# A change to a kernel

A Trainium2 kernel in Tile for eight cores. Each change is traced through the code before it is run; then its result is given, and at the end why.

## The inputs

From the reference program:

~~~python
D_MODEL = 1024
BATCH = 1
SEQ = 512
DEPTH = 1
CHUNK = 64
EPS = 1e-6
LRU_WIDTH = D_MODEL
LRU_BLOCKS = 16
LRU_BLOCK = LRU_WIDTH // LRU_BLOCKS
CONV_WIDTH = 4
LRU_C = 8.0
N_Q_HEADS = 16
N_KV_HEADS = 4
HEAD_DIM = 64
Q_GROUP = N_Q_HEADS // N_KV_HEADS
ATTN_WIDTH = N_Q_HEADS * HEAD_DIM
KV_WIDTH = N_KV_HEADS * HEAD_DIM
WINDOW = 128
WINDOW_CHUNKS = WINDOW // CHUNK
ROPE_THETA = 500000.0
ROPE_DIM = HEAD_DIM // 4
PEER_HEADS = 8
N_KEYS = 128
N_EXPERTS = N_KEYS * N_KEYS
PEER_QDIM = 256
PEER_HALF = PEER_QDIM // 2
PEER_TOPK = 16
PEER_TOKEN_BLOCK = 128
IN_SPLITS = [LRU_WIDTH, LRU_WIDTH, ATTN_WIDTH, KV_WIDTH, KV_WIDTH, D_MODEL, D_MODEL]
IN_COLS = sum(IN_SPLITS)
IN_OFFSETS = [int(o) for o in np.cumsum(IN_SPLITS)[:-1]]
kernel_name = "hybrid_rglru_swa_peer_block"
_drawn_inputs = setup_float32
def setup_float32(seed: int = 0) -> dict:
    key = jax.random.key(0)
    ks = jax.random.split(key, 24)
    f32 = jnp.float32
    L = DEPTH
    def nrm(k, shape, scale):
        return jax.random.normal(k, shape, f32) * scale
    a0 = jax.random.uniform(ks[10], (L, LRU_WIDTH), f32, 0.9, 0.999)
    return {
        "x": nrm(ks[0], (BATCH, SEQ, D_MODEL), 1.0),
        "norm_mix_g": 1.0 + nrm(ks[1], (L, D_MODEL), 0.02),
        "w_in": nrm(ks[2], (L, D_MODEL, IN_COLS), D_MODEL ** -0.5),
        "b_in": nrm(ks[3], (L, IN_COLS), 0.02),
        "conv_w": nrm(ks[4], (L, CONV_WIDTH, LRU_WIDTH), CONV_WIDTH ** -0.5),
        "conv_b": nrm(ks[5], (L, LRU_WIDTH), 0.02),
        "w_rg": nrm(ks[6], (L, LRU_BLOCKS, LRU_BLOCK, LRU_BLOCK), LRU_BLOCK ** -0.5),
        "b_rg": nrm(ks[7], (L, LRU_BLOCKS, LRU_BLOCK), 0.02),
        "w_ig": nrm(ks[8], (L, LRU_BLOCKS, LRU_BLOCK, LRU_BLOCK), LRU_BLOCK ** -0.5),
        "b_ig": nrm(ks[9], (L, LRU_BLOCKS, LRU_BLOCK), 0.02),
        "lru_L": jnp.log(a0) - jnp.log1p(-a0),
        "q_norm_g": 1.0 + nrm(ks[11], (L, HEAD_DIM), 0.02),
        "k_norm_g": 1.0 + nrm(ks[12], (L, HEAD_DIM), 0.02),
        "attn_sinks": nrm(ks[13], (L, N_Q_HEADS), 0.5),
        "w_o_lru": nrm(ks[14], (L, LRU_WIDTH, D_MODEL), LRU_WIDTH ** -0.5),
        "w_o_attn": nrm(ks[15], (L, ATTN_WIDTH, D_MODEL), ATTN_WIDTH ** -0.5),
        "w_out": nrm(ks[16], (L, D_MODEL, D_MODEL), D_MODEL ** -0.5),
        "norm_ffn_g": 1.0 + nrm(ks[17], (L, D_MODEL), 0.02),
        "peer_w_q": nrm(ks[18], (L, D_MODEL, PEER_HEADS * PEER_QDIM), D_MODEL ** -0.5),
        "peer_b_q": nrm(ks[19], (L, PEER_HEADS * PEER_QDIM), 0.02),
        "peer_sub_keys": nrm(ks[20], (L, PEER_HEADS, 2, N_KEYS, PEER_HALF), PEER_HALF ** -0.5),
        "peer_u": nrm(ks[21], (L, N_EXPERTS, D_MODEL), D_MODEL ** -0.5),
        "peer_v": nrm(ks[22], (L, N_EXPERTS, D_MODEL), 0.5),
    }
def setup_float32(seed=0):
    import zlib
    import numpy as np
    out = dict(_drawn_inputs(seed))
    spreads = {}
    factors = {'b_rg': 19.624, 'b_ig': 16.038, 'q_norm_g': 5.186, 'k_norm_g': 5.924, 'attn_sinks': 8.0}
    for name, (base, spread) in spreads.items():
        noise = np.random.default_rng([zlib.crc32(name.encode()), seed]).standard_normal(out[name].shape)
        drawn = base * np.exp(spread * noise) if base else spread * noise
        out[name] = __import__('jax').numpy.asarray(drawn.astype(out[name].dtype))
    for name, factor in factors.items():
        out[name] = (out[name] * factor).astype(out[name].dtype)
    return out
def setup_inputs():
    return {k: jnp.asarray(v).astype(jnp.bfloat16) for k, v in setup_float32(0).items()}
~~~

## The kernel

This version passes the check below. Lines that stand in the diff are not repeated here, as marked.

~~~python
import numpy as np
import ml_dtypes
from contextlib import ExitStack
import concourse.bass as bass
import concourse.tile as tile
from concourse import mybir
BF = mybir.dt.bfloat16
F32 = mybir.dt.float32
I32 = mybir.dt.int32
U16 = mybir.dt.uint16
ALU = mybir.AluOpType
AF = mybir.ActivationFunctionType
AX = mybir.AxisListType.X
ET = mybir.EngineType
EPS = 1e-6
ALL8 = ("core_a", "core_b", "hbm")
GROUPS = [list(range(8))]
SYNC = mybir.DependencyInfo(mybir.DependencyClass.Sync, mybir.DependencyReason.DATA)
def input_shard_spec():
    return {
        "conv_w": (None, None, ALL8),
        "conv_b": (None, ALL8),
        "w_rg": (None, ALL8, None, None),
        "b_rg": (None, ALL8, None),
        "w_ig": (None, ALL8, None, None),
        "b_ig": (None, ALL8, None),
        "lru_L": (None, ALL8),
        "attn_sinks": (None, ALL8),
        "peer_w_q": (None, None, ALL8),
        "peer_b_q": (None, ALL8),
        "peer_sub_keys": (None, ALL8, None, None, None),
        "peer_u": (None, ALL8, None),
        "peer_v": (None, ALL8, None),
    }
def _constants():
    pos = np.arange(512, dtype=np.float32)
    inv = np.float32(500000.0) ** (-np.arange(0, 16, 2, dtype=np.float32) / np.float32(16))
    ang = pos[:, None] * inv[None, :].astype(np.float32)
    cos, sin = np.cos(ang).T.astype(np.float32), np.sin(ang).T.astype(np.float32)
    cs = np.zeros((16, 2, 512), np.float32)
    cs[0:8, 0], cs[8:16, 0] = cos, cos
    cs[0:8, 1], cs[8:16, 1] = -sin, sin
    pt = np.zeros((128, 128), np.float32)
    blk = np.zeros((128, 128), np.float32)
    for h in (0, 64):
        blk[h:h + 64, h:h + 64] = 1.0
# ... lines 47 to 63 stand in the diff
    def exchange(dst, src, **kw):
        red = "reduce" in kw
        with tc.collective(replica_groups=GROUPS, shared_outs=[dst], shared_ins=[src] if red else [], sems=1) as cc:
            (r,) = cc.sems
            inc = cc.remote_dma_broadcast_einops(dst, src, remote_sem=r, **kw)
            cc.wait_inc(r, inc, acquire=[dst], acquire_for_writing=[src] if red else [])
    with ExitStack() as es:
        P0 = es.enter_context(tc.sbuf_pool(name="p0", bufs=1))
        PS = es.enter_context(tc.psum_pool(name="psum", bufs=8))
# ... lines 73 to 79 stand in the diff
        keysF = P0.tile([128, 2, 128], F32, name="keysF")
        wq = P0.tile([128, 8, 256], BF, name="wq")
# ... lines 82 to 88 stand in the diff
        v.memset(epsc[:, 0:1], EPS)
        v.memset(epsc[:, 1:2], 1e-30)
        v.memset(epsc[:, 2:3], 1.0)
        eps_b, tiny_b, one_b = epsc[:, 0:1], epsc[:, 1:2], epsc[:, 2:3]
        FR = ExitStack()
        PF = FR.enter_context(tc.sbuf_pool(name="front", bufs=1))
        PW = FR.enter_context(tc.sbuf_pool(name="wmix", bufs=1))
# ... lines 96 to 104 stand in the diff
        wrg = PF.tile([128, 2, 128], BF, name="wrg")
        sinkb = PF.tile([128, 1], BF, name="sinkb")
        sink = PF.tile([128, 1], F32, name="sink")
        wol = PW.tile([128, 8, 1024], BF, name="wol")
        woa = PW.tile([128, 8, 1024], BF, name="woa")
        wout = PW.tile([128, 8, 1024], BF, name="wout")
# ... lines 111 to 162 stand in the diff
        gp.dma_start(out=rows[6:7, :], in_=ins["b_ig"].rearrange("o b e -> o (b e)"))
        gp.dma_start(out=rows[7:8, :], in_=ins["lru_L"][:, :])
        for j in range(2):
            gp.dma_start(out=rows[8:9, j * 64:(j + 1) * 64], in_=ins["q_norm_g"][:, :])
# ... lines 167 to 172 stand in the diff
        for h in range(2):
            gp.dma_start(out=sinkb[h * 64:(h + 1) * 64, :], in_=ins["attn_sinks"][:, h:h + 1].to_broadcast([64, 1]))
        gm = PF.tile([128, 8], F32, name="gm")
        hb = PF.tile([128, 12], F32, name="hb")
        gs = PF.tile([128, 2], F32, name="gs")
        Ct = PF.tile([128, 2, 512], F32, name="Ct")
        Pq = PF.tile([128, 2, 128], F32, name="Pq")
        lnr = PF.tile([128, 512], F32, name="lnr")
        rbc = PF.tile([128, 512], F32, name="rbc")
        rmsr = PF.tile([1, 512], BF, name="rmsr")
        qk = PF.tile([128, 2, 512], F32, name="qk")
        qks = PF.tile([128, 2, 512], BF, name="qks")
        rsq = PF.tile([128, 2, 512], F32, name="rsq")
        qn = PF.tile([128, 512], F32, name="qn")
        kn = PF.tile([128, 576], F32, name="kn")
        vT = PF.tile([64, 576], BF, name="vT")
        P = PF.tile([128, 8, 128], BF, name="P")
        PT = PF.tile([128, 8, 128], BF, name="PT")
        vw = PF.tile([128, 8, 64], BF, name="vw")
        mx = PF.tile([128, 8], F32, name="mx")
        nmx = PF.tile([128, 8], F32, name="nmx")
        den = PF.tile([128, 8], F32, name="den")
        esk = PF.tile([128, 8], F32, name="esk")
        rec = PF.tile([128, 8], F32, name="rec")
        lx = PF.tile([128, 515], F32, name="lx")
        xc = PF.tile([128, 512], F32, name="xc")
        xcb = PF.tile([128, 512], BF, name="xcb")
        thr_ = PF.tile([128, 512], F32, name="th_r")
        thi = PF.tile([128, 512], F32, name="th_i")
# ... lines 202 to 207 stand in the diff
        ysL = P0.tile([128, 8, 3, 64], BF, name="ysL")
        yrL = P0.tile([128, 8, 3, 64], BF, name="yrL")
# ... lines 210 to 251 stand in the diff
        sc.activation(hb[:, 2:3], hb[:, 2:3], AF.Exp, scale=-1.0)
        sc.activation(hb[:, 2:3], hb[:, 2:3], AF.Ln, bias=one_b)
        v.tensor_scalar(hb[:, 3:4], vec[:, 7:8], 0.0, None, ALU.min)
        v.tensor_tensor(hb[:, 4:5], hb[:, 3:4], hb[:, 2:3], ALU.subtract)
        v.tensor_scalar(hb[:, 5:6], hb[:, 4:5], 4.0, None, ALU.mult)
        v.tensor_scalar(hb[:, 6:7], hb[:, 4:5], -4.0, None, ALU.mult)
        hb_rg, hb_ig, ls4, nls4 = hb[:, 0:1], hb[:, 1:2], hb[:, 5:6], hb[:, 6:7]
        v.memset(hb[:, 8:9], float(0.5 * np.log(0.5)))
        lnh = hb[:, 8:9]
        v.tensor_copy(sink[:], sinkb[:])
        v.tensor_scalar(gs[:, 0:1], vec[:, 8:9], 0.125, None, ALU.mult)
        v.tensor_copy(gs[:, 1:2], vec[:, 9:10])
        for j in range(2):
            gp.tensor_scalar(Pq[:, j, :], pmat, gs[:, j:j + 1], None, ALU.mult)
# ... lines 266 to 298 stand in the diff
            v.tensor_tensor(t2[:], p_r[j][:], St, ALU.mult)
# ... lines 300 to 323 stand in the diff
            for h in range(2):
                hp = slice(h * 64, (h + 1) * 64)
                pe.matmul(S[n // 4][hp, (n % 4) * 128:(n % 4 + 1) * 128], qn[hp, n * 64:(n + 1) * 64], kn[hp, n * 64:n * 64 + 128], start=True, stop=True)
        v.memset(S[0][:, 0:64], -1e30)
        p_vt = ps(BF, 1024)
        for n in range(8):
            pe.transpose(p_vt[:, n * 64:(n + 1) * 64], vT[:, n * 64:n * 64 + 128], ident[0:64, 0:64])
        for hf in range(2):
# ... lines 332 to 337 stand in the diff
            sc.activation(esk[:, cs], nmx[:, cs], AF.Exp, bias=sink[:, 0:1])
            v.tensor_tensor(den[:, cs], den[:, cs], esk[:, cs], ALU.add)
            v.reciprocal(rec[:, cs], den[:, cs])
            v.tensor_tensor(P[:, cs, :], P[:, cs, :], rec[:, cs].unsqueeze(2).to_broadcast([128, 4, 128]), ALU.mult)
# ... lines 342 to 355 stand in the diff
            for m in range(4):
                pe.transpose(p_t[:, m * 128:(m + 1) * 128], P[:, hf * 4 + m, :], ident)
            v.tensor_copy(PT[:, hf * 4:hf * 4 + 4, :].rearrange("p a b -> p (a b)"), p_t[:, 0:512])
        for n in range(8):
            for h in range(2):
# ... lines 361 to 367 stand in the diff
        exchange(yrA[:], ysA[:], rearrange="R p S f -> S p R f")
        f3 = lambda t: t[:].rearrange("p (a b) -> p a b", a=8)
        m1 = P0.tile([128, 8, 64], F32, name="m1")
        m2 = P0.tile([128, 8, 64], F32, name="m2")
        mg = P0.tile([128, 8, 64], BF, name="mg")
        hsq = P0.tile([128, 8, 64], BF, name="hsq")
        rh = P0.tile([128, 64], F32, name="rh")
# ... lines 375 to 390 stand in the diff
        p_hs = ps()
        for k in range(8):
            pe.matmul(p_hs[:, 0:64], ones, hsq[:, k, :], start=(k == 0), stop=(k == 7))
        sc.activation(rh[:], p_hs[:, 0:64], AF.Ln, scale=1.0 / 1024, bias=eps_b)
        sc.activation(rh[:], rh[:], AF.Exp, scale=-0.5)
# ... lines 396 to 420 stand in the diff
            p_qq = ps()
            for k in range(8):
# ... lines 423 to 428 stand in the diff
        for bk in range(2):
            p_sc = ps()
            for b in range(4):
                tt, j = bk * 2 + b // 2, b % 2
                pe.matmul(p_sc[:, b * 128:(b + 1) * 128], q2[:, j, tt * 128:(tt + 1) * 128], keysF[:, j, :], start=True, stop=True)
            v.scalar_tensor_tensor(enc[:, bk * 4:(bk + 1) * 4, :].bitcast(I32), p_sc[:].rearrange("p (a b) -> p a b", a=4).bitcast(I32), -128,
                                   iota_lo[:].unsqueeze(1).to_broadcast([128, 4, 128]), ALU.bitwise_and, ALU.bitwise_or)
            for b in range(bk * 4, bk * 4 + 4):
# ... lines 437 to 449 stand in the diff
        idxf = PB.tile([128, 8, 16], F32, name="idxf")
        code1 = PB.tile([128, 4, 16], F32, name="code1")
        v.tensor_scalar(idxi[:], top[:].bitcast(I32), 127, None, ALU.bitwise_and)
        v.tensor_copy(idxf[:], idxi[:])
        s4 = top[:].rearrange("p (h a) k -> p h a k", a=2)
        i4 = idxf[:].rearrange("p (h a) k -> p h a k", a=2)
        v.tensor_scalar(code1[:], i4[:, :, 0, :], 128.0, 8192.0, ALU.mult, ALU.add)
        cand = PB.tile([128, 4, NC], F32, name="cand")
        ctmp = PB.tile([128, 4, NC], F32, name="ctmp")
        codes = PB.tile([128, 4, NC], F32, name="codes")
        off = 0
        for a0, na, nb in SEGS:
            w = na * nb
            for dst, A_, B_ in ((cand, s4[:, :, 0, :], s4[:, :, 1, :]), (codes, code1[:], i4[:, :, 1, :])):
                if nb == 1:
                    v.tensor_tensor(dst[:, :, off:off + w], A_[:, :, a0:a0 + na], B_[:, :, 0:1].to_broadcast([128, 4, na]), ALU.add)
                elif na == 1:
                    v.tensor_tensor(dst[:, :, off:off + w], A_[:, :, a0:a0 + 1].to_broadcast([128, 4, nb]), B_[:, :, 0:nb], ALU.add)
                else:
                    v.tensor_tensor(dst[:, :, off:off + w].rearrange("p h (a b) -> p h a b", a=na),
                                    A_[:, :, a0:a0 + na].unsqueeze(3).to_broadcast([128, 4, na, nb]),
                                    B_[:, :, 0:nb].unsqueeze(2).to_broadcast([128, 4, na, nb]), ALU.add)
            off += w
        best = PB.tile([128, 4, 16], F32, name="best")
        for h in range(4):
            v.max(best[:, h, 0:8], cand[:, h, :])
            v.match_replace(ctmp[:, h, :], best[:, h, 0:8], cand[:, h, :], -3e38)
            v.max(best[:, h, 8:16], ctmp[:, h, :])
        ex = PB.tile([128, 4, NC], F32, name="ex")
        sel = PB.tile([128, 4, NC], F32, name="sel")
        zz = PB.tile([128, 4], F32, name="zz")
        word = PB.tile([128, 4, NC], I32, name="word")
        wb = word[:].bitcast(BF).rearrange("p h (c two) -> p h c two", two=2)
        wu = word[:].bitcast(U16).rearrange("p h (c two) -> p h c two", two=2)
# ... lines 484 to 490 stand in the diff
        v.reciprocal(zz[:], zz[:])
        v.tensor_tensor(wb[:, :, :, 0], ex[:], bc(zz[:].unsqueeze(2)), ALU.mult)
        w16 = PB.tile([128, 4, 16], F32, name="w16")
        wf = word[:].bitcast(F32)
        for h in range(4):
            v.max(w16[:, h, 0:8], wf[:, h, :])
            v.match_replace(ctmp[:, h, :], w16[:, h, 0:8], wf[:, h, :], -1.0)
            v.max(w16[:, h, 8:16], ctmp[:, h, :])
        w16b = w16[:].rearrange("p h k -> p (h k)").bitcast(BF).rearrange("p (c two) -> p c two", two=2)
        w16u = w16[:].rearrange("p h k -> p (h k)").bitcast(U16).rearrange("p (c two) -> p c two", two=2)
        eid = PB.tile([128, 3, 64], U16, name="eid")
        slot = PB.tile([128, 3, 64], BF, name="slot")
        v.tensor_scalar(eid[:, 0, :], w16u[:, :, 1], 8192.0, None, ALU.subtract)
        v.tensor_scalar(eid[:, 1, :], eid[:, 0, :], 7, None, ALU.logical_shift_right)
        v.tensor_scalar(eid[:, 2, :], eid[:, 0, :], 127, None, ALU.bitwise_and)
        v.tensor_copy(slot[:, 0, :], w16b[:, :, 0])
        v.tensor_copy(slot[:, 1:3, :], eid[:, 1:3, :])
        sS = PB.tile([16, 8, 3, 64], BF, name="sS")
        sT = PB.tile([128, 3, 64], BF, name="sT")
        for c in range(3):
            p_sl = ps(BF, 1024)
            for tt in range(4):
# ... lines 513 to 520 stand in the diff
            OI = PP.tile([128, 128, 16], BF, tag="OI", name="OI")
            bt = lambda r: sT[:, r, tk].unsqueeze(1).to_broadcast([128, 128, 16])
# ... lines 523 to 561 stand in the diff
~~~

## The check

Each version is built for the chip and then run in the instruction-level simulator with its race detector on. The run must end, and the outputs must be finite and agree with the reference within bounds. A version can fail by a data race, a semaphore race, a deadlock, NaN or inf, wrong values, a read of memory that it has not written, or a refusal by the build. The simulator fills memory that was never written with NaN and refuses most reads of bytes that still belong to an earlier tile. Tile gives a tile its slot at its first write; tiles of one tag take their slots in the order in which the code first writes them, while other ready work may be reordered; a deadlock over slots is found when the kernel is built.

## Change 1, to the kernel above

~~~diff
--- before.py
+++ after.py
@@ -47,17 +47,21 @@
         for m in range(8):
             pt[h + m + 8, h + m] = 1.0
             pt[h + m, h + m + 8] = 1.0
-    own = (np.arange(128)[:, None] // 16 == np.arange(8)[None, :]).astype(np.float32)
-    f = np.concatenate([pt, np.eye(128, dtype=np.float32), own], axis=1)
+    f = np.concatenate([pt, np.eye(128, dtype=np.float32)], axis=1)
+    sel = np.zeros((8, 64, 4, 128), ml_dtypes.bfloat16)
+    for r in range(8):
+        for t in range(64):
+            sel[r, t, t // 16, r * 16 + t % 16] = 1.0
     b = np.concatenate([np.eye(128), blk, np.ones((128, 128))], axis=1).astype(ml_dtypes.bfloat16)
-    return cs, np.ascontiguousarray(f), np.ascontiguousarray(b)
+    return cs, np.ascontiguousarray(f), np.ascontiguousarray(b), sel.reshape(8 * 64, 512)
 def kernel(tc, ins, outs):
     nc = tc.nc
     v, sc, gp, pe, sy = nc.vector, nc.scalar, nc.gpsimd, nc.tensor, nc.sync
     out = outs[0]
-    cs_np, cf_np, cb_np = _constants()
+    cs_np, cf_np, cb_np, sel_np = _constants()
     cs_d = nc.inline_tensor(cs_np, name="cs_tab")
     cf_d = nc.inline_tensor(cf_np, name="cf_tab")
+    sel_d = nc.inline_tensor(sel_np, name="sel_tab")
     cb_d = nc.inline_tensor(cb_np, name="cb_tab")
     def after(a, b):
         tc.add_manual_dep(a.ins, b.ins.name, SYNC, reason="order")
@@ -73,7 +77,7 @@
         def ps(dt=F32, n=512):
             return PS.tile([128, n], dt, tag="mm", name="mm")
         cb = P0.tile([128, 384], BF, name="cb")
-        cf = P0.tile([128, 264], F32, name="cf")
+        cf = P0.tile([128, 256], F32, name="cf")
         vec = P0.tile([128, 32], F32, name="vec")
         UTa = P0.tile([128, 8, 1024], BF, name="UTa")
         keysT = P0.tile([128, 2, 128], BF, name="keysT")
@@ -82,7 +86,7 @@
         iota_lo = P0.tile([128, 128], I32, name="iota_lo")
         xown = P0.tile([128, 8, 64], F32, name="xown")
         hT = P0.tile([128, 8, 64], F32, name="hT")
-        own = P0.tile([128, 1], F32, name="own")
+        selo = P0.tile([64, 4, 128], BF, name="selo")
         ident, onesblk, ones = cb[:, 0:128], cb[:, 128:256], cb[:, 256:384]
         pmat, identF = cf[:, 0:128], cf[:, 128:256]
         epsc = P0.tile([128, 4], F32, name="epsc")
@@ -96,9 +100,10 @@
         rows = PF.tile([28, 128], BF, name="rows")
         rowg = PF.tile([8, 128], BF, name="rowg")
         xT = PF.tile([128, 8, 512], BF, name="xT")
-        wA = PF.tile([128, 8, 768], BF, name="wA")
-        wH = PF.tile([128, 8, 832], BF, name="wH")
-        wL = PF.tile([128, 8, 256], BF, name="wL")
+        warm = PF.tile([128, 512], BF, name="warm")
+        wA = PF.tile([128, 8, 832], BF, name="wA")
+        xh = PF.tile([128, 8, 512], BF, name="xh")
+        xl = PF.tile([128, 8, 512], BF, name="xl")
         sqx = PF.tile([128, 8, 512], BF, name="sqx")
         tab = PF.tile([128, 2, 512], F32, name="tab")
         brow = PF.tile([1, 832], BF, name="brow")
@@ -111,52 +116,48 @@
         x = ins["x"][0]
         w_in = ins["w_in"][0].rearrange("(k p) c -> p k c", p=128)
         b_in = ins["b_in"]
+        v.memset(warm[:], 0.0)
         gp.memset(tab[:, 0, :], 1.0)
         gp.memset(tab[:, 1, :], 0.0)
         gp.memset(wrg[:], 0.0)
-        gp.iota(iota_lo[:], [[1, 128]], base=0, channel_multiplier=0)
         with tc.manual_schedule(engines={ET.SP}):
             sy.dma_start(out=rowg[:], in_=ins["norm_mix_g"][0].rearrange("(k p) -> k p", p=128))
             sy.dma_start(out=cb[:], in_=cb_d[:, :])
-            for k in range(4):
-                sy.dma_start_transpose(out=xT[:, k, :], in_=x[:, k * 128:(k + 1) * 128])
+            sy.dma_start_transpose(out=xT[:, 0:4, :], in_=x[:, 0:512])
             pid = sy.partition_id()
             kvc = sy.snap(pid // 2)
             def load_w(lo, n, col):
                 sy.dma_start(out=wA[:, :, lo:lo + n], in_=w_in[:, :, bass.ds(col, n)])
-            load_w(256, 128, pid * 128)
-            for k in range(4, 8):
-                sy.dma_start_transpose(out=xT[:, k, :], in_=x[:, k * 128:(k + 1) * 128])
+            def load_b(lo, n, col):
+                sy.dma_start(out=brow[0:1, lo:lo + n], in_=b_in[:, bass.ds(col, n)])
             load_w(0, 128, pid * 128 + 2048)
             load_w(128, 64, kvc * 64 + 3072)
-            sy.dma_start(out=brow[0:1, 320:448], in_=b_in[:, bass.ds(pid * 128, 128)])
-            sy.dma_start(out=brow[0:1, 0:128], in_=b_in[:, bass.ds(pid * 128 + 2048, 128)])
-            for j in range(2):
-                sy.dma_start(out=brow[0:1, 128 + 64 * j:192 + 64 * j], in_=b_in[:, bass.ds(kvc * 64 + 3072, 64)])
+            sy.dma_start_transpose(out=xT[:, 4:8, :], in_=x[:, 512:1024])
+            load_w(320, 128, pid * 128)
+            load_b(0, 128, pid * 128 + 2048)
+            load_b(128, 64, kvc * 64 + 3072)
+            load_b(192, 64, kvc * 64 + 3072)
+            load_b(320, 128, pid * 128)
             sy.dma_start(out=cf[:], in_=cf_d[:, :])
-            load_w(384, 128, pid * 128 + 1024)
-            sy.dma_start(out=brow[0:1, 448:576], in_=b_in[:, bass.ds(pid * 128 + 1024, 128)])
-            load_w(192, 64, kvc * 64 + 3328)
-            sy.dma_start(out=brow[0:1, 256:320], in_=b_in[:, bass.ds(kvc * 64 + 3328, 64)])
-            load_w(512, 128, pid * 128 + 3584)
-            sy.dma_start(out=brow[0:1, 576:704], in_=b_in[:, bass.ds(pid * 128 + 3584, 128)])
-            load_w(640, 128, pid * 128 + 4608)
-            sy.dma_start(out=brow[0:1, 704:832], in_=b_in[:, bass.ds(pid * 128 + 4608, 128)])
-            sy.dma_start_transpose(out=keysT[:].rearrange("p a b -> p (a b)"), in_=ins["peer_sub_keys"][0].rearrange("h a k d -> (h a k) d"))
-            for k in range(8):
-                sy.dma_start_transpose(out=UTa[:, k, :], in_=ins["peer_u"][0, 0:1024, k * 128:(k + 1) * 128])
-            chain = []
+            sy.dma_start(out=selo[:].rearrange("p c r -> p (c r)"), in_=sel_d[bass.ds(pid * 64, 64), :])
+            load_w(256, 64, kvc * 64 + 3328)
+            load_w(448, 128, pid * 128 + 1024)
+            load_w(576, 128, pid * 128 + 3584)
+            load_w(704, 128, pid * 128 + 4608)
+            load_b(256, 64, kvc * 64 + 3328)
+            load_b(448, 128, pid * 128 + 1024)
+            load_b(576, 128, pid * 128 + 3584)
+            load_b(704, 128, pid * 128 + 4608)
+            chain = [sy.dma_start_transpose(out=keysT[:].rearrange("p a b -> p (a b)"), in_=ins["peer_sub_keys"][0].rearrange("h a k d -> (h a k) d"))]
             for wt, nm in ((wol, "w_o_lru"), (woa, "w_o_attn"), (wout, "w_out")):
                 src = ins[nm][0].rearrange("(k p) c -> p k c", p=128)
                 for q in range(4):
                     d = sy.dma_start(out=wt[:, q * 2:(q + 1) * 2, :], in_=src[:, q * 2:(q + 1) * 2, :])
-                    if len(chain) >= 2:
-                        after(d, chain[-2])
+                    if len(chain) >= 3:
+                        after(d, chain[-3])
                     chain.append(d)
             d = sy.dma_start(out=wq[:], in_=ins["peer_w_q"][0].rearrange("(k p) c -> p k c", p=128))
-            after(d, chain[-2])
-        for h in (0, 64):
-            gp.dma_start(out=tab[h:h + 16, :, :], in_=cs_d[:, :, :])
+            after(d, chain[-3])
         gp.dma_start(out=rows[0:4, :], in_=ins["conv_w"][0])
         gp.dma_start(out=rows[4:5, :], in_=ins["conv_b"][:, :])
         gp.dma_start(out=rows[5:6, :], in_=ins["b_rg"].rearrange("o b e -> o (b e)"))
@@ -167,6 +168,8 @@
             gp.dma_start(out=rows[9:10, j * 64:(j + 1) * 64], in_=ins["k_norm_g"][:, :])
         gp.dma_start(out=rows[10:18, :], in_=ins["norm_ffn_g"][0].rearrange("(k p) -> k p", p=128))
         gp.dma_start(out=rows[18:20, :], in_=ins["peer_b_q"][0].rearrange("(k p) -> k p", p=128))
+        for h in (0, 64):
+            gp.dma_start(out=tab[h:h + 16, :, :], in_=cs_d[:, :, :])
         for n, wname in enumerate(("w_rg", "w_ig")):
             for b in range(2):
                 gp.dma_start(out=wrg[b * 64:(b + 1) * 64, n, b * 64:(b + 1) * 64], in_=ins[wname][0, b])
@@ -202,6 +205,8 @@
         TT = PF.tile([128, 512], F32, name="TT")
         l1 = PF.tile([128, 512], F32, name="l1")
         lg = PF.tile([128, 512], F32, name="lg")
+        lgu = PF.tile([128, 512], F32, name="lgu")
+        lgt = PF.tile([128, 512], F32, name="lgt")
         gt = [PF.tile([128, 512], F32, name=f"gt{j}") for j in range(2)]
         ysA = P0.tile([128, 8, 64], BF, name="ysA")
         yrA = P0.tile([128, 8, 64], BF, name="yrA")
@@ -210,42 +215,50 @@
         gp.memset(kn[:, 0:64], 0.0)
         gp.memset(vT[:, 0:64], 0.0)
         gp.memset(lx[:, 0:3], 0.0)
+        gp.iota(iota_lo[:], [[1, 128]], base=0, channel_multiplier=0)
         vpid = nc.vector.partition_id()
-        ORD = ExitStack()
-        ORD.enter_context(tc.manual_schedule(engines={ET.Activation, ET.PE}))
+        es.enter_context(tc.manual_schedule(engines={ET.Activation, ET.PE}))
         sc.preload_act_table_set("natural_log_exp_and_others")
+        p_w = ps()
+        for n in range(8):
+            pe.matmul(p_w[:], warm[:, 0:128], warm[:], start=True, stop=True)
         p_g = ps(BF, 1024)
         pe.transpose(p_g[:, 0:8], rowg[:], ident[0:8, 0:8])
         v.tensor_copy(gm[:], p_g[:, 0:8])
         for k in range(8):
-            v.tensor_scalar(wH[:, k, 320:448], wA[:, k, 256:384], gm[:, k:k + 1], None, ALU.mult)
-        p_ss, p_x, p_q, p_k = ps(), ps(), ps(), ps()
-        for k in range(8):
-            if k % 3 == 2:
+            gk = gm[:, k:k + 1]
+            if k in (2, 5):
                 gp.tensor_tensor(sqx[:, k, :], xT[:, k, :], xT[:, k, :], ALU.mult)
             else:
                 sc.activation(sqx[:, k, :], xT[:, k, :], AF.Square)
-            pe.matmul(p_x[:], wH[:, k, 320:448], xT[:, k, :], start=(k == 0), stop=False)
-        for k in range(8):
-            gk = gm[:, k:k + 1]
-            v.tensor_scalar(wH[:, k, 0:128], wA[:, k, 0:128], gk, None, ALU.mult)
-            wk2 = wA[:, k, 128:192].unsqueeze(1).to_broadcast([128, 2, 64])
-            h2 = wH[:, k, 128:256].rearrange("p (a b) -> p a b", a=2)
-            v.tensor_scalar(h2, wk2, gk, None, ALU.mult)
-            v.scalar_tensor_tensor(wL[:, k, 0:128], wA[:, k, 0:128], gk, wH[:, k, 0:128], ALU.mult, ALU.subtract)
-            v.scalar_tensor_tensor(wL[:, k, 128:256].rearrange("p (a b) -> p a b", a=2), wk2, gk, h2, ALU.mult, ALU.subtract)
-        for k in range(8):
-            pe.matmul(p_ss[:], ones, sqx[:, k, :], start=(k == 0), stop=(k == 7))
+            if k % 2:
+                sc.activation(xh[:, k, :], xT[:, k, :], AF.Copy, scale=gk)
+            else:
+                v.tensor_scalar(xh[:, k, :], xT[:, k, :], gk, None, ALU.mult)
+            v.scalar_tensor_tensor(xl[:, k, :], xT[:, k, :], gk, xh[:, k, :], ALU.mult, ALU.subtract)
+        v.tensor_copy(wA[:, :, 192:256], wA[:, :, 128:192])
+        p_ss, p_x, p_q, p_k = ps(), ps(), ps(), ps()
+        for hf in range(2):
+            K = range(hf * 4, hf * 4 + 4)
+            for k in K:
+                pe.matmul(p_ss[:], ones, sqx[:, k, :], start=(k == 0), stop=(k == 7))
+            if hf:
+                for k in range(8):
+                    pe.matmul(p_x[:], wA[:, k, 320:448], xh[:, k, :], start=(k == 0), stop=False)
+            for xx in (xh, xl):
+                for k in K:
+                    pe.matmul(p_q[:], wA[:, k, 0:128], xx[:, k, :], start=(k == 0 and xx is xh), stop=False)
+                    pe.matmul(p_k[:], wA[:, k, 128:256], xx[:, k, :], start=(k == 0 and xx is xh), stop=False)
+                if hf and xx is xh:
+                    pe.matmul(p_x[:], brow[0:1, 320:448], rmsr[:], start=False, stop=True)
+        pe.matmul(p_q[:], brow[0:1, 0:128], rmsr[:], start=False, stop=True)
+        pe.matmul(p_k[:], brow[0:1, 128:256], rmsr[:], start=False, stop=True)
+        p_r = ps(BF, 1024)
+        pe.transpose(p_r[:, 0:20], rows[0:20, :], ident[0:20, 0:20])
+        v.tensor_copy(vec[:, 0:20], p_r[:, 0:20])
         sc.activation(lnr[:], p_ss[:], AF.Ln, scale=1.0 / 1024, bias=eps_b)
         sc.activation(rmsr[:], lnr[0:1, :], AF.Exp, scale=0.5)
         sc.activation(rbc[:], lnr[:], AF.Exp, scale=-0.5)
-        for k in range(8):
-            pe.matmul(p_q[:], wH[:, k, 0:128], xT[:, k, :], start=(k == 0), stop=False)
-            pe.matmul(p_k[:], wH[:, k, 128:256], xT[:, k, :], start=(k == 0), stop=False)
-        pe.matmul(p_x[:], brow[0:1, 320:448], rmsr[:], start=False, stop=True)
-        p_r = ps(BF, 1024)
-        pe.transpose(p_r[:, 0:20], rows[0:20, :], ident[0:20, 0:20])
-        v.tensor_copy(vec[:, 0:20], p_r[:, 0:20])
         cw, cbias, gffn, bq = vec[:, 0:4], vec[:, 4:5], vec[:, 10:18], vec[:, 18:20]
         v.tensor_scalar(hb[:, 0:2], vec[:, 5:7], 0.5, None, ALU.mult)
         sc.activation(hb[:, 2:3], vec[:, 7:8], AF.Abs)
@@ -266,33 +279,24 @@
             gp.tensor_scalar(Ct[:, j, :], tab[:, 0, :], gs[:, j:j + 1], None, ALU.mult)
         St = tab[:, 1, :]
         v.tensor_tensor(lx[:, 3:515], p_x[:], rbc[:], ALU.mult)
+        v.tensor_tensor(qk[:, 0, :], p_q[:], rbc[:], ALU.mult)
+        v.tensor_tensor(qk[:, 1, :], p_k[:], rbc[:], ALU.mult)
         v.tensor_scalar(xc[:], lx[:, 0:512], cw[:, 0:1], cbias, ALU.mult, ALU.add)
         for k in range(1, 4):
             v.scalar_tensor_tensor(xc[:], lx[:, k:k + 512], cw[:, k:k + 1], xc[:], ALU.mult, ALU.add)
         v.tensor_copy(xcb[:], xc[:])
-        for k in range(8):
-            pe.matmul(p_q[:], wL[:, k, 0:128], xT[:, k, :], start=False, stop=False)
-            pe.matmul(p_k[:], wL[:, k, 128:256], xT[:, k, :], start=False, stop=False)
-        pe.matmul(p_q[:], brow[0:1, 0:128], rmsr[:], start=False, stop=True)
-        pe.matmul(p_k[:], brow[0:1, 128:256], rmsr[:], start=False, stop=True)
+        p_s, p_r = [ps(), ps()], [ps(), ps()]
+        for j in range(2):
+            sc.activation(qks[:, j, :], qk[:, j, :], AF.Square)
+            pe.matmul(p_s[j][:], onesblk, qks[:, j, :], start=True, stop=True)
+        for j in range(2):
+            pe.matmul(p_r[j][:], Pq[:, j, :], qk[:, j, :], start=True, stop=True)
         p_rg, p_ig = ps(), ps()
         pe.matmul(p_rg[:], wrg[:, 0, :], xcb[:], start=True, stop=True)
         pe.matmul(p_ig[:], wrg[:, 1, :], xcb[:], start=True, stop=True)
-        sc.preload_act_table_set("gelu_apprx_tanh_and_others")
-        sc.activation(thr_[:], p_rg[:], AF.Tanh, scale=0.5, bias=hb_rg)
-        sc.activation(thi[:], p_ig[:], AF.Tanh, scale=0.5, bias=hb_ig)
-        sc.activation(TT[:], thr_[:], AF.Tanh, scale=nls4, bias=nls4)
-        sc.preload_act_table_set("natural_log_exp_and_others")
-        v.tensor_tensor(qk[:, 0, :], p_q[:], rbc[:], ALU.mult)
-        v.tensor_tensor(qk[:, 1, :], p_k[:], rbc[:], ALU.mult)
-        p_s, p_r = [None, None], [None, None]
-        for j in range(2):
-            sc.activation(qks[:, j, :], qk[:, j, :], AF.Square)
-            p_s[j], p_r[j] = ps(), ps()
-            pe.matmul(p_s[j][:], onesblk, qks[:, j, :], start=True, stop=True)
-            pe.matmul(p_r[j][:], Pq[:, j, :], qk[:, j, :], start=True, stop=True)
         for j in range(2):
             sc.activation(rsq[:, j, :], p_s[j][:], AF.Ln, scale=1.0 / 64, bias=eps_b)
+        for j in range(2):
             sc.activation(rsq[:, j, :], rsq[:, j, :], AF.Exp, scale=-0.5)
             gp.tensor_tensor(qk[:, j, :], qk[:, j, :], Ct[:, j, :], ALU.mult)
             t2 = PF.tile([128, 512], F32, name=f"t2{j}")
@@ -300,24 +304,28 @@
             v.tensor_tensor(qk[:, j, :], qk[:, j, :], t2[:], ALU.add)
             dst = qn[:] if j == 0 else kn[:, 64:576]
             v.tensor_tensor(dst, qk[:, j, :], rsq[:, j, :], ALU.mult)
-        for k in range(8):
-            v.tensor_scalar(wH[:, k, 256:320], wA[:, k, 192:256], gm[:, k:k + 1], None, ALU.mult)
-            v.tensor_scalar(wH[:, k, 448:832], wA[:, k, 384:768], gm[:, k:k + 1], None, ALU.mult)
+        sc.preload_act_table_set("exp_and_others")
+        sc.activation(thr_[:], p_rg[:], AF.Tanh, scale=0.5, bias=hb_rg)
+        sc.activation(TT[:], thr_[:], AF.Tanh, scale=nls4, bias=nls4)
+        sc.activation(thi[:], p_ig[:], AF.Tanh, scale=0.5, bias=hb_ig)
+        sc.activation(thr_[:], thr_[:], AF.Exp, scale=ls4, bias=ls4)
         def proj(lo, m):
             t = ps()
             for k in range(8):
-                pe.matmul(t[0:m, :], wH[:, k, lo:lo + m], xT[:, k, :], start=(k == 0), stop=False)
+                pe.matmul(t[0:m, :], wA[:, k, lo:lo + m], xh[:, k, :], start=(k == 0), stop=False)
             pe.matmul(t[0:m, :], brow[0:1, lo:lo + m], rmsr[:], start=False, stop=True)
             return t
         p_v = proj(256, 64)
         v.tensor_tensor(vT[:, 64:576], p_v[0:64, :], rbc[0:64, :], ALU.mult)
         p_lg = proj(448, 128)
         v.tensor_tensor(lg[:], p_lg[:], rbc[:], ALU.mult)
-        sc.activation(thr_[:], thr_[:], AF.Exp, scale=ls4, bias=ls4)
+        sc.activation(lgu[:], lg[:], AF.Square)
+        gp.tensor_scalar(lgu[:], lgu[:], 0.044715, 1.0, ALU.mult, ALU.add)
+        gp.tensor_tensor(lgu[:], lgu[:], lg[:], ALU.mult)
+        sc.preload_act_table_set("natural_log_exp_and_others")
         sc.activation(l1[:], TT[:], AF.Ln, bias=one_b)
         sc.activation(TT[:], TT[:], AF.Ln, bias=tiny_b)
         v.tensor_tensor(l1[:], TT[:], l1[:], ALU.subtract)
-        sc.activation(l1[:], l1[:], AF.Exp, scale=0.5, bias=lnh)
         v.scalar_tensor_tensor(xc[:], thi[:], 1.0, xc[:], ALU.add, ALU.mult)
         S = [ps(), ps()]
         for n in range(8):
@@ -332,6 +340,11 @@
             cs = slice(hf * 4, hf * 4 + 4)
             v.tensor_reduce(mx[:, cs], S[hf][:].rearrange("p (a b) -> p a b", a=4), AX, ALU.max)
             v.tensor_scalar(nmx[:, cs], mx[:, cs], sink[:, 0:1], -1.0, ALU.max, ALU.mult)
+        sc.preload_act_table_set("exp_and_others")
+        sc.activation(l1[:], l1[:], AF.Exp, scale=0.5, bias=lnh)
+        p_gt = [proj(576 + 128 * j, 128) for j in range(2)]
+        for hf in range(2):
+            cs = slice(hf * 4, hf * 4 + 4)
             for m in range(4):
                 n = hf * 4 + m
                 sc.activation(P[:, n, :], S[hf][:, m * 128:(m + 1) * 128], AF.Exp, bias=nmx[:, n:n + 1], accum_out=den[:, n:n + 1])
@@ -342,14 +355,14 @@
         v.tensor_copy(vw[:].rearrange("p a b -> p (a b)"), p_vt[:, 0:512])
         v.tensor_tensor(xc[:], xc[:], l1[:], ALU.mult)
         v.tensor_tensor_scan(l1[:], thr_[:], xc[:], 0.0, ALU.mult, ALU.add)
-        p_gt = [proj(576 + 128 * j, 128) for j in range(2)]
         for j in range(2):
             v.tensor_tensor(gt[j][:], p_gt[j][:], rbc[:], ALU.mult)
-        sc.preload_act_table_set("gelu_apprx_tanh_and_others")
-        sc.activation(lg[:], lg[:], AF.Gelu_apprx_tanh)
-        v.tensor_tensor(ysL[:, :, 0, :], l1[:].rearrange("p (a b) -> p a b", a=8), lg[:].rearrange("p (a b) -> p a b", a=8), ALU.mult)
-        for j in range(2):
-            sc.activation(ysL[:, :, 1 + j, :], gt[j][:].rearrange("p (a b) -> p a b", a=8), AF.Tanh, scale=0.5)
+        f8 = lambda t: t[:].rearrange("p (a b) -> p a b", a=8)
+        sc.activation(lgt[:], lgu[:], AF.Tanh, scale=0.7978845608028654)
+        for j in range(2):
+            sc.activation(ysL[:, :, 1 + j, :], f8(gt[j]), AF.Tanh, scale=0.5)
+        v.scalar_tensor_tensor(lg[:], lgt[:], 1.0, lg[:], ALU.add, ALU.mult)
+        v.scalar_tensor_tensor(ysL[:, :, 0, :], f8(l1), 0.5, f8(lg), ALU.mult, ALU.mult)
         p_y = ps()
         for hf in range(2):
             p_t = ps(BF, 1024)
@@ -361,7 +374,6 @@
                 pe.matmul(p_y[h * 64:(h + 1) * 64, n * 64:(n + 1) * 64], vw[:, n, :], PT[:, n, h * 64:(h + 1) * 64], start=True, stop=True)
         v.tensor_copy(ysA[:].rearrange("p a b -> p (a b)"), p_y[:])
         v.tensor_copy(xown[:], xT[:, :, bass.ds(vpid * 64, 64)])
-        v.tensor_copy(own[:], cf[:, bass.ds(vpid + 256, 1)])
         v.tensor_copy(keysF[:], keysT[:])
         fl = lambda t: t[:].rearrange("p s a t -> p s (a t)")
         exchange(fl(yrL), fl(ysL), rearrange="R p S f -> S p R f")
@@ -375,16 +387,22 @@
         hn = P0.tile([128, 8, 64], BF, name="hn")
         def mix(w, src):
             t = ps()
+            mm0 = None
             for n in range(8):
                 for k in range(8):
-                    pe.matmul(t[:, n * 64:(n + 1) * 64], w[:, k, n * 128:(n + 1) * 128], src(k), start=(k == 0), stop=(k == 7))
-            return t
-        p_ol = mix(wol, lambda k: yrL[:, k, 0, :])
+                    mm = pe.matmul(t[:, n * 64:(n + 1) * 64], w[:, k, n * 128:(n + 1) * 128], src(k), start=(k == 0), stop=(k == 7))
+                    mm0 = mm0 or mm
+            return t, mm0
+        p_ol, _ = mix(wol, lambda k: yrL[:, k, 0, :])
         v.scalar_tensor_tensor(m1[:], yrL[:, :, 1, :], 1.0, f3(p_ol), ALU.add, ALU.mult)
-        p_oa = mix(woa, lambda k: yrA[:, k, :])
+        p_oa, mma = mix(woa, lambda k: yrA[:, k, :])
+        usrc = ins["peer_u"][0]
+        for q in range(2):
+            d = sy.dma_start_transpose(out=UTa[:, q * 4:(q + 1) * 4, :], in_=usrc[0:1024, q * 512:(q + 1) * 512])
+            after(d, mma)
         v.scalar_tensor_tensor(m2[:], yrL[:, :, 2, :], 1.0, f3(p_oa), ALU.add, ALU.mult)
         v.tensor_tensor(mg[:], m1[:], m2[:], ALU.add)
-        p_h = mix(wout, lambda k: mg[:, k, :])
+        p_h, _ = mix(wout, lambda k: mg[:, k, :])
         v.scalar_tensor_tensor(hT[:], f3(p_h), 0.5, xown[:], ALU.mult, ALU.add)
         sc.preload_act_table_set("natural_log_exp_and_others")
         sc.activation(hsq[:], hT[:], AF.Square)
@@ -396,25 +414,28 @@
         v.tensor_tensor(m1[:], hT[:], gffn.unsqueeze(2).to_broadcast([128, 8, 64]), ALU.mult)
         v.tensor_tensor(hn[:], m1[:], rh[:].unsqueeze(1).to_broadcast([128, 8, 64]), ALU.mult)
         sc.preload_act_table_set("gelu_apprx_tanh_and_others")
-        ORD.close()
         FR.close()
         PB = es.enter_context(tc.sbuf_pool(name="back", bufs=1, reuse_waits="tile"))
+        PP = es.enter_context(tc.sbuf_pool(name="piece", bufs=2, reuse_waits="tile"))
         hnr = PB.tile([128, 8, 8, 64], BF, name="hnr")
         UTb = PB.tile([128, 8, 1024], BF, name="UTb")
         V = PB.tile([128, 16, 1024], BF, name="V")
         act = PB.tile([128, 16, 4, 128], BF, name="act")
-        hres = PB.tile([128, 4, 1024], F32, name="hres")
         iota_e = PB.tile([128, 128, 16], BF, name="iota_e")
+        hrow = PB.tile([64, 1024], BF, name="hrow")
         gp.iota(iota_e[:], [[1, 128], [0, 16]], base=0, channel_multiplier=0, allow_small_or_imprecise_dtypes=True)
         exchange(hnr[:].rearrange("p r k t -> p r (k t)"), hn[:].rearrange("p k t -> p (k t)"), repeat="R p f -> S p R f")
-        for c in range(4):
-            hrep = PB.tile([128, 8, 8, 16], F32, tag="hrep", name="hrep")
-            gp.tensor_copy(hrep[:], hT[:, :, c * 16:(c + 1) * 16].unsqueeze(2).to_broadcast([128, 8, 8, 16]))
-            for g in range(2):
-                p_ht = ps()
-                for k in range(4):
-                    pe.transpose(p_ht[:, k * 128:(k + 1) * 128], hrep[:, g * 4 + k].rearrange("p r t -> p (r t)"), identF)
-                sc.activation(hres[:, c, g * 512:(g + 1) * 512], p_ht[:], AF.Copy, scale=own[:, 0:1])
+        def u_tile(i):
+            p_a = ps()
+            U_, ii = (UTa, i) if i < 8 else (UTb, i - 8)
+            for k in range(8):
+                pe.matmul(p_a[:], U_[:, k, ii * 128:(ii + 1) * 128], hnr[:, :, k, :], start=(k == 0), stop=(k == 7))
+            sc.activation(act[:, i].rearrange("p c (r t) -> p r c t", r=8), p_a[:].rearrange("p (r c t) -> p r c t", r=8, c=4), AF.Gelu_apprx_tanh)
+        for g in range(2):
+            p_ht = ps()
+            for k in range(4):
+                pe.transpose(p_ht[0:64, k * 128:(k + 1) * 128], hT[:, g * 4 + k, :], identF)
+            sc.activation(hrow[:, g * 512:(g + 1) * 512], p_ht[0:64, :], AF.Copy)
         q2 = PB.tile([128, 2, 512], F32, name="q2")
         first = None
         for j in range(2):
@@ -423,6 +444,16 @@
                 mm = pe.matmul(p_qq[:], wq[:, k, j * 128:(j + 1) * 128], hnr[:, :, k, :], start=(k == 0), stop=(k == 7))
                 first = first or mm
             v.tensor_scalar(q2[:, j, :], p_qq[:], bq[:, j:j + 1], None, ALU.add)
+        u_tile(0)
+        vsrc = ins["peer_v"][0].rearrange("(i p) d -> p i d", p=128)
+        for q in range(2):
+            d = sy.dma_start_transpose(out=UTb[:, q * 4:(q + 1) * 4, :], in_=usrc[1024:2048, q * 512:(q + 1) * 512])
+            after(d, first)
+        vl = []
+        for q in range(8):
+            d = sy.dma_start(out=V[:, q * 2:(q + 1) * 2, :], in_=vsrc[:, q * 2:(q + 1) * 2, :])
+            after(d, vl[-2] if q > 1 else first)
+            vl.append(d)
         enc = PB.tile([128, 8, 128], F32, name="enc")
         tmp = PB.tile([128, 8, 128], F32, name="tmp")
         top = PB.tile([128, 8, 16], F32, name="top")
@@ -437,13 +468,8 @@
                 v.max(top[:, b, 0:8], enc[:, b, :])
                 v.match_replace(tmp[:, b, :], top[:, b, 0:8], enc[:, b, :], -3e38)
                 v.max(top[:, b, 8:16], tmp[:, b, :])
-        vsrc = ins["peer_v"][0].rearrange("(i p) d -> p i d", p=128)
-        for k in range(8):
-            d = sy.dma_start_transpose(out=UTb[:, k, :], in_=ins["peer_u"][0, 1024:2048, k * 128:(k + 1) * 128])
-            after(d, first)
-        for q in range(8):
-            d = sy.dma_start(out=V[:, q * 2:(q + 1) * 2, :], in_=vsrc[:, q * 2:(q + 1) * 2, :])
-            after(d, first)
+        for i in range(1, 5):
+            u_tile(i)
         SEGS = ((0, 1, 16), (1, 1, 8), (2, 2, 5), (4, 4, 3), (8, 8, 1))
         NC = 54
         idxi = PB.tile([128, 8, 16], I32, name="idxi")
@@ -484,7 +510,11 @@
         bc = lambda ap: ap.to_broadcast([128, 4, NC])
         v.tensor_tensor(ex[:], cand[:], bc(best[:, :, 0:1]), ALU.subtract)
         v.tensor_tensor(sel[:], cand[:], bc(best[:, :, 15:16]), ALU.is_ge)
+        sc.preload_act_table_set("exp_and_others")
         sc.activation(ex[:], ex[:], AF.Exp)
+        sc.preload_act_table_set("gelu_apprx_tanh_and_others")
+        for i in range(5, 8):
+            u_tile(i)
         v.tensor_tensor(wu[:, :, :, 1], codes[:], sel[:], ALU.mult)
         v.tensor_tensor(ex[:], ex[:], sel[:], ALU.mult)
         v.tensor_reduce(zz[:], ex[:], AX, ALU.add)
@@ -513,8 +543,8 @@
                 pe.transpose(p_sl[0:16, tt * 128:(tt + 1) * 128], slot[:, c, tt * 16:(tt + 1) * 16], ident)
             v.tensor_copy(sS[:, :, c, :], p_sl[0:16, 0:512].rearrange("p (s t) -> p s t", s=8))
         exchange(sT[:].rearrange("p c t -> p (c t)"), sS[:].rearrange("p s c t -> p s (c t)"), rearrange="R k S f -> S (R k) f")
-        PP = es.enter_context(tc.sbuf_pool(name="piece", bufs=2, reuse_waits="tile"))
         Gr = [PB.tile([128, 8, 16, 16], BF, name=f"Gr{c}") for c in range(4)]
+        UN = {0: (8, 9, 10), 1: (11, 12), 2: (13, 14), 3: (15,)}
         for c in range(4):
             tk = slice(c * 16, (c + 1) * 16)
             OJ = PP.tile([128, 128, 16], BF, tag="OJ", name="OJ")
@@ -523,39 +553,33 @@
             v.tensor_tensor(OJ[:], iota_e[:], bt(2), ALU.is_equal)
             v.tensor_tensor(OI[:], iota_e[:], bt(1), ALU.is_equal)
             v.tensor_tensor(OI[:], OI[:], bt(0), ALU.mult)
+            for i in UN[c]:
+                u_tile(i)
             Gs = PP.tile([128, 8, 16, 16], BF, name="Gs")
             for t4 in range(4):
                 p_G = ps()
                 for u in range(4):
                     pe.matmul(p_G[:, u * 128:(u + 1) * 128], OJ[:, :, t4 * 4 + u], OI[:, :, t4 * 4 + u], start=True, stop=True)
                 dst = Gs[:, :, :, t4 * 4:(t4 + 1) * 4].rearrange("p s i t -> p t s i")
-                srcp = p_G[:].rearrange("p (t s i) -> p t s i", t=4, s=8)
-                if t4 % 2:
-                    sc.activation(dst, srcp, AF.Copy)
-                else:
-                    v.tensor_copy(dst, srcp)
+                sc.activation(dst, p_G[:].rearrange("p (t s i) -> p t s i", t=4, s=8), AF.Copy)
             g2 = lambda t: t[:].rearrange("p s i t -> p s (i t)")
             exchange(g2(Gr[c]), g2(Gs), rearrange="R p S f -> S p R f")
-        for i in range(16):
-            p_a = ps()
-            U_, ii = (UTa, i) if i < 8 else (UTb, i - 8)
-            for k in range(8):
-                pe.matmul(p_a[:], U_[:, k, ii * 128:(ii + 1) * 128], hnr[:, :, k, :], start=(k == 0), stop=(k == 7))
-            sc.activation(act[:, i].rearrange("p c (r t) -> p r c t", r=8), p_a[:].rearrange("p (r c t) -> p r c t", r=8, c=4), AF.Gelu_apprx_tanh)
+        oview = out[0].rearrange("(r c q) d -> c r q d", r=8, c=4)
         for c in range(4):
             for e in range(4):
                 ie = slice(e * 4, e * 4 + 4)
                 a4 = act[:, ie, c, :].rearrange("p i (r t) -> p i r t", r=8)
                 v.tensor_tensor(a4, a4, Gr[c][:, :, ie, :].rearrange("p r i t -> p i r t"), ALU.mult)
-            Rp = PP.tile([128, 1024], BF, tag="OJ", name="Rp")
-            p_o = [ps(), ps()]
-            for i in range(16):
-                for d in range(2):
-                    pe.matmul(p_o[d][:], act[:, i, c, :], V[:, i, d * 512:(d + 1) * 512], start=(i == 0), stop=(i == 15))
             for d in range(2):
-                v.tensor_tensor(Rp[:, d * 512:(d + 1) * 512], p_o[d][:], hres[:, c, d * 512:(d + 1) * 512], ALU.add)
-            acc = PP.tile([16, 1024], BF, name="acc")
-            gat = PP.tile([128, 1024], BF, tag="OI", name="gat")
-            exchange(acc[:], Rp[:], reduce="R (S q) f -> S q f", op=ALU.add)
-            exchange(gat[:], acc[:], repeat="R q f -> S (R q) f")
-            sy.dma_start(out=out[0].rearrange("(r c q) d -> c r q d", r=8, c=4)[c], in_=gat[:])
+                ds_ = slice(d * 512, (d + 1) * 512)
+                p_o = ps()
+                pe.matmul(p_o[:], selo[:, c, :], hrow[:, ds_], start=True, stop=False)
+                for i in range(16):
+                    pe.matmul(p_o[:], act[:, i, c, :], V[:, i, ds_], start=False, stop=(i == 15))
+                Rp = PP.tile([128, 512], BF, tag="Rp", name="Rp")
+                acc = PP.tile([16, 512], BF, tag="acc", name="acc")
+                gat = PP.tile([128, 512], BF, tag="gat", name="gat")
+                v.tensor_copy(Rp[:], p_o[:])
+                exchange(acc[:], Rp[:], reduce="R (S q) f -> S q f", op=ALU.add)
+                exchange(gat[:], acc[:], repeat="R q f -> S (R q) f")
+                sy.dma_start(out=oview[c][:, :, ds_], in_=gat[:])
~~~

### Trace

1. The diff in order.
- `_constants`: drops `own`, adds `sel` (512 x 512 bf16). `cf` shrinks to 256 columns and `selo` [64,4,128] replaces `own`.
- Front tiles: `warm`, `wA` with 832 columns, and `xh`, `xl` in place of `wH`, `wL`.
- Loads: transposes merged four blocks at a time, `load_b` added, weight chain of depth 3, `UTa` moved later.
- `lgu`, `lgt` are added, and the ACT/PE manual schedule now lasts to the end of the kernel.
- Front: warm-up matmuls `p_w`; the norm gain goes into `xh`/`xl`; all of p_ss, p_x, p_q, p_k are issued in one block before the `lnr`/`rmsr`/`rbc` activations.
- Attention: table sets reordered, gelu built from Tanh, `p_gt` earlier.
- Mix returns its first matmul. Back: `hrow`, `u_tile` interleaved, V chained, and the residual enters through a `selo` matmul.
- Tail: half-width `Rp`, `acc`, `gat` with their own tags.

2. Constants. `f` is 128 + 128 = 256 columns, which matches `cf`. `sel.reshape(512, 512)` sliced by `bass.ds(pid * 64, 64)` gives [64,512], the flattened `selo`. For r=0, t=17: c=1, column 1. For r=7, t=63: c=3, column 127. The old `own` factor kept the 16 columns belonging to the core, and `selo` places the same 16 tokens, so the mapping agrees.

3. Weight columns. The loads fill `wA` at 0:128, 128:192, 256:320, 320:448, 448:576, 576:704 and 704:832. Who writes 192:256, read by `wA[:, k, 128:256]`? `v.tensor_copy(wA[:, :, 192:256], wA[:, :, 128:192])` precedes those matmuls in the code. `brow` has the same seven pieces plus `load_b(192, 64, ...)`, 832 in all. No hole.

4. Split precision. For k=0, `xh` is the bf16 rounding of x times gain, and `xl` is the remainder from `scalar_tensor_tensor`. Matmuls over k=0..7 with both give the product that `wH` + `wL` gave. `start` is true only for k=0 with `xh`, once per bank. p_ss, p_x, p_q and p_k are separate one-bank tiles, so one group's clear of written-bits stays in its own bank.

5. The rms row. The bias term multiplies `brow` by `rmsr`, so `rmsr` must hold sqrt(mean + eps). The new order of the lines is:
`pe.matmul(p_x[:], brow[0:1, 320:448], rmsr[:], start=False, stop=True)` inside `if hf and xx is xh`,
`pe.matmul(p_q[:], brow[0:1, 0:128], rmsr[:], start=False, stop=True)`,
`pe.matmul(p_k[:], brow[0:1, 128:256], rmsr[:], start=False, stop=True)`,
then `p_r`, its transpose and copy, and only then
`sc.activation(lnr[:], p_ss[:], AF.Ln, ...)` and `sc.activation(rmsr[:], lnr[0:1, :], AF.Exp, scale=0.5)`.
Is there an earlier writer of `rmsr`? It is created with `rmsr = PF.tile([1, 512], BF, name="rmsr")`. Between that line and the p_x matmul, the memsets touch kn, vT and lx, and the vector and ACT writes touch gm, sqx, xh, xl and wA. None writes `rmsr`.

6. Could scheduling repair the order? Tile derives dependencies from accesses in the order the code makes them. With the read first, the later Exp becomes a write after a read and is ordered behind the matmul, not ahead of it. PE is also in `manual_schedule`, so the matmul stays where it is written. In the passing code the Exp into `rmsr` stood above `pe.matmul(p_x[:], brow[0:1, 320:448], rmsr[:], ...)`; the diff moves the reads above that unchanged context line. On hf=0 no `rmsr` read occurs; on hf=1, after four p_q/p_k pairs of `xh`, the read of 512 unwritten bf16 values occurs. The tile has not even had its first write, so it has no slot of its own. This is a read of memory never written, on every schedule and every core. Had it gone on, NaN would enter p_x, p_q and p_k.

7. PSUM slots, eight of one bank. First writes in order: p_w, p_g, p_ss, p_x, p_q, p_k, p_r, p_s[0] fill eight. p_s[1] takes a slot freed by p_w or p_g, whose last users are earlier PE matmuls and the `gm` copy. p_r[0] and p_r[1] reuse p_g and p_ss; p_rg and p_ig follow p_x and p_q, read into `lx` and `qk` by VectorE before. No release depends on a later PE instruction here. Later, S[0], S[1], p_vt, p_gt[0], p_gt[1], p_y and one p_t are seven.

8. SBUF space, front phase, unpadded: P0 about 45,200 bytes, `wmix` 49,152, `front` about 113,000, so near 207,400 of the roughly 212,992 usable. That leaves somewhat over 5 KiB. The back phase is about 196,200, with `hres` and `hrep` gone. Neither sum refuses the build.

9. Gelu. `lgu` = (1 + 0.044715 x²)x, Tanh with scale 0.79788, then (t+1)·x, then 0.5 in the `ysL` operation: the tanh form, as before. GpSimd works only on SBUF here. Every Tanh, Exp and Ln follows a preload; the Trainium skill's page on ScalarE lists tanh in the `exp_and_others` set.

10. Tail. `p_ht[0:64, ...]` receives the transpose of hT [128,64], and `hrow` is [64,1024]. The `selo` matmul has K=64 with `start=True`, followed by 16 matmuls with stop at i=15, on one bank. The UTa transposes and the UTb and V loads are all issued from SP, so there is one transposing stream. The act tiles 0, 1–4, 5–7 and 8–15 cover all sixteen before the last loop.

11. Weighing. The only certain fault is step 5: three bias matmuls read `rmsr` ahead of its sole writer, and no printed line fills it before. It is met early, before any exchange. The builder could object to reading a tile without a slot, or the NaN could be reported further on, but the root is an unwritten read. The forecast is a failure by a read of memory never written.

Verdict before the run: it reads memory that it has not written, or goes out of bounds (chance of passing: 4 in 100).

### Result

The version read memory that it had not written, or went out of bounds.

~~~text
concourse.bass_interp.WorkerFailure: Worker process crashed during simulation: 1 (exit code 1), 2 (exit code 1), 3 (exit code 1), 4 (exit code 1), 5 (exit code 1), 6 (exit code 1), 7 (exit code 1), 8 (exit code 1)
Worker 1 raised RuntimeError: Attempt to read data for sbuf tensor rmsr_207 (id: 41) accessed memory that's uninitialized
(The other workers' errors are in this exception's `raised`, and on stderr.)
~~~

## Trying a fix

Step 5 found it: the message's `rmsr_207` (id 41) is the tile `rmsr`, read by three bias matmuls before its sole writer. The repair moves the `lnr`, `rmsr` and `rbc` activations directly behind the last `p_ss` matmul, leaving the change's matmul block intact.

~~~diff
--- before.py
+++ after.py
@@ -244,4 +244,7 @@
                 pe.matmul(p_ss[:], ones, sqx[:, k, :], start=(k == 0), stop=(k == 7))
             if hf:
+                sc.activation(lnr[:], p_ss[:], AF.Ln, scale=1.0 / 1024, bias=eps_b)
+                sc.activation(rmsr[:], lnr[0:1, :], AF.Exp, scale=0.5)
+                sc.activation(rbc[:], lnr[:], AF.Exp, scale=-0.5)
                 for k in range(8):
                     pe.matmul(p_x[:], wA[:, k, 320:448], xh[:, k, :], start=(k == 0), stop=False)
@@ -257,7 +260,4 @@
         pe.transpose(p_r[:, 0:20], rows[0:20, :], ident[0:20, 0:20])
         v.tensor_copy(vec[:, 0:20], p_r[:, 0:20])
-        sc.activation(lnr[:], p_ss[:], AF.Ln, scale=1.0 / 1024, bias=eps_b)
-        sc.activation(rmsr[:], lnr[0:1, :], AF.Exp, scale=0.5)
-        sc.activation(rbc[:], lnr[:], AF.Exp, scale=-0.5)
         cw, cbias, gffn, bq = vec[:, 0:4], vec[:, 4:5], vec[:, 10:18], vec[:, 18:20]
         v.tensor_scalar(hb[:, 0:2], vec[:, 5:7], 0.5, None, ALU.mult)
~~~

On `hf` = 1 `p_ss` is complete, so `Ln` and both `Exp` have their input, and each bias matmul now follows the write of `rmsr`. ScalarE waits only for matmuls already issued, so the manual order closes no cycle. PSUM first writes and SBUF totals stay the same. The remaining risk is a fault in the long, so far unreached tail: the exchanges, the bf16 residual or the reused piece tiles. Chance of passing: 83 in 100.

The patched version passed the check.

The run confirms the patch under the simulator; the patched version was not run on a chip. It cures the fault: the three bias matmuls now read a written `rmsr`. The change's matmul block keeps its order. In exchange, TensorE, held to code order, may have to wait for the `rmsr` Exp before the p_x bias matmul. The tail that the forecast feared passed as well, and no other printed place needs mending.

## Why change 1 failed

The rule is Tile's dependency tracking, as step 6 applies it: a dependency follows the order in which the code makes its accesses. A write traced after a read is held behind that read, so no schedule brings it forward.

Before the change, the same bias matmuls stood below the Exp, and that position alone protected them. The later reads in `proj` stayed below it throughout.

A chip would be harmed: by the code's order the bias of p_x, p_q and p_k is multiplied by whatever bytes lie there, not the root mean square (not run).

The trace in hindsight. Step 5 decided it, listing the writes before the p_x bias matmul and finding none to `rmsr`; step 6 showed why Tile cannot restore the order.

Step 7 is false in "First writes in order: p_w, p_g, p_ss, p_x, p_q, p_k". The first p_x matmul sits under `if hf:`, so the order is p_ss, p_q, p_k, p_x. By the same slip "p_rg and p_ig follow p_x and p_q" rests on that wrong order. p_x, p_q and p_k are all read by VectorE, into `lx` and `qk`, before those matmuls in the code, so its conclusion stands, and the patched version was built and passed with the same order of first writes. Step 2 is loose in "kept the 16 columns": `scale=own[:, 0:1]` acted per partition after the transpose, so it kept 16 partitions; the mapping agrees all the same.

The first result settles step 11's doubt: the build did not object, and the simulator stopped on the read itself. Step 6's NaN spreading was not run.

To carry over. When a change moves instructions, check each operand's writer against the new position of every read: in Tile a writer traced below its reader is ordered after it.
